# A change to a kernel

A Trainium2 kernel in raw Bass. Each change is traced through the code before it is run; then its result is given, and at the end why.

## The inputs

From the reference program:

~~~python
D_MODEL = 1024
BATCH = 1
SEQ = 256
DEPTH = 1
MEM_LEN = 256
EPS = 1e-5
NEG = -1e30
RET_HEADS = 4
RET_DK = 64
RET_DV = 128
RET_CHUNK = 128
MOBA_HEADS = 8
MOBA_HD = 64
MOBA_BLOCK = 256
MOBA_TOPK = 3
MOBA_QCHUNK = 32
MEM_HEADS = 4
MEM_HD = 128
N_BRANCH = 3
N_EXPERTS = 32
TOP_K = 4
D_FF = D_MODEL
SWIGLU_LIMIT = 7.0
SWIGLU_ALPHA = 1.702
MOE_BLOCK = 256
RET_Q = RET_HEADS * RET_DK
RET_V = RET_HEADS * RET_DV
MOBA_W = MOBA_HEADS * MOBA_HD
MEM_W = MEM_HEADS * MEM_HD
IN_SPLITS = (RET_Q, RET_Q, RET_V, RET_V, MOBA_W, MOBA_W, MOBA_W, MEM_W, N_BRANCH * D_MODEL)
D_IN = sum(IN_SPLITS)
SPLIT_POINTS = tuple(int(v) for v in np.cumsum(IN_SPLITS)[:-1])
kernel_name = "hybrid_retention_moba_memory_moe"
_drawn_inputs = setup_inputs
def setup_inputs(seed: int = 0) -> dict:
    key = jax.random.key(seed)
    ks = jax.random.split(key, 24)
    f32 = jnp.float32
    def nrm(k, shape, fan_in):
        return jax.random.normal(k, shape, f32) * (fan_in ** -0.5)
    def gain(k, shape):
        return 1.0 + 0.02 * jax.random.normal(k, shape, f32)
    L = DEPTH
    return {
        "x": jax.random.normal(ks[0], (BATCH, SEQ, D_MODEL), f32),
        "mem": jax.random.normal(ks[1], (BATCH, MEM_LEN, D_MODEL), f32),
        "g_mix": gain(ks[2], (L, D_MODEL)),
        "w_in": nrm(ks[3], (L, D_MODEL, D_IN), D_MODEL),
        "b_gate": 0.01 * jax.random.normal(ks[4], (L, N_BRANCH * D_MODEL), f32),
        "g_ret_out": gain(ks[5], (L, RET_DV)),
        "g_moba_q": gain(ks[6], (L, MOBA_HD)),
        "g_moba_k": gain(ks[7], (L, MOBA_HD)),
        "g_mem": gain(ks[8], (L, D_MODEL)),
        "w_mem_kv": nrm(ks[9], (L, D_MODEL, 2 * MEM_W), D_MODEL),
        "g_mem_q": gain(ks[10], (L, MEM_HD)),
        "g_mem_k": gain(ks[11], (L, MEM_HD)),
        "w_br_ret": nrm(ks[12], (L, RET_V, D_MODEL), RET_V),
        "w_br_moba": nrm(ks[13], (L, MOBA_W, D_MODEL), MOBA_W),
        "w_br_mem": nrm(ks[14], (L, MEM_W, D_MODEL), MEM_W),
        "w_out": nrm(ks[15], (L, D_MODEL, D_MODEL), D_MODEL),
        "g_ffn": gain(ks[16], (L, D_MODEL)),
        "w_router": nrm(ks[17], (L, D_MODEL, N_EXPERTS), D_MODEL),
        "b_router": 0.01 * jax.random.normal(ks[18], (L, N_EXPERTS), f32),
        "w_mlp1": nrm(ks[19], (L, N_EXPERTS, D_MODEL, 2 * D_FF), D_MODEL),
        "b_mlp1": 0.01 * jax.random.normal(ks[20], (L, N_EXPERTS, 2 * D_FF), f32),
        "w_mlp2": nrm(ks[21], (L, N_EXPERTS, D_FF, D_MODEL), D_FF),
        "b_mlp2": 0.01 * jax.random.normal(ks[22], (L, N_EXPERTS, D_MODEL), f32),
    }
def setup_inputs(seed=0):
    import zlib
    import numpy as np
    out = dict(_drawn_inputs(seed))
    spreads = {}
    factors = {'b_gate': 3.87,
     'g_moba_q': 11.473,
     'g_moba_k': 2.851,
     'g_mem': 4.56,
     'g_mem_q': 2.995,
     'g_mem_k': 2.812,
     'b_mlp1': 21.599,
     'b_mlp2': 24.789,
     'g_ret_out': 5.028,
     'b_router': 3.814,
     'g_ffn': 2.829}
    for name, (base, spread) in spreads.items():
        noise = np.random.default_rng([zlib.crc32(name.encode()), seed]).standard_normal(out[name].shape)
        drawn = base * np.exp(spread * noise) if base else spread * noise
        out[name] = __import__('jax').numpy.asarray(drawn.astype(out[name].dtype))
    for name, factor in factors.items():
        out[name] = (out[name] * factor).astype(out[name].dtype)
    return out
~~~

## The kernel

This version passes the check below. Parts that the changes do not touch are left out, as marked.

~~~python
import concourse.bass as bass
from concourse import mybir
from contextlib import ExitStack
F32 = mybir.dt.float32
F32R = mybir.dt.float32r
I32 = mybir.dt.int32
U32 = mybir.dt.uint32
ALU = mybir.AluOpType
ACT = mybir.ActivationFunctionType
AX = mybir.AxisListType
P = 128
S = 256
TT = S // P
D = 1024
KC = D // P
# ... lines 16 to 19 left out
NE = 32
# ... lines 21 to 23 left out
SL = 64
# ... lines 25 to 29 left out
BRANCH_ORDER = [(n, br) for n in range(2) for br in ("moba", "ret", "mem")]
# ... lines 31 to 35 left out
UNITS = [(g, hk) for g, (_, kc) in enumerate(GROUPS) for hk in range(kc // 4)]
N_MIX = len(UNITS)
# ... lines 38 to 40 left out
SPLIT_UNITS = [m for m, (g, _) in enumerate(UNITS) if GROUPS[g][0] not in NATIVE_GROUPS]
# ... lines 42 to 46 left out
W1U, W2U = 8, 4
IU = W1U + W2U
Q_GROUPS = ["rqk", "mq", "mk", "cq", "ck"]
# ... lines 50 to 54 left out
        units = [m for m in SPLIT_UNITS if UNITS[m][0] == g]
# ... lines 56 to 100 left out
LATE = [("cnt",), ("off",), ("tabT",), ("tab",)] + [("b2", t, n) for t in range(TT) for n in range(2)]
END = IU
LATE_PE = {(0, 2): [("tab",)], (0, END): LATE[4:6], (1, 0): [LATE[6]], (1, 1): [LATE[7]]}
LATE_DVE = {(0, 0): [("tab",)], (0, END): LATE[4:6], (1, 0): LATE[6:8]}
# ... lines 105 to 143 left out
def build(nc, a, out):
    ctx = ExitStack()
    with ctx:
        def sem(name):
            return ctx.enter_context(nc.semaphore(name))
        def sb(name, shape, dt=F32, scope=ctx):
            return scope.enter_context(nc.sbuf_tensor(name, shape, dt))
        first = ExitStack()
# ... lines 152 to 154 left out
        first = ExitStack()
# ... lines 156 to 158 left out
        X = sb("X", [P, TT, D])
        first = ExitStack()
# ... lines 161 to 163 left out
        first = ExitStack()
        mTl = sb("mTl", [P, KC, S], F32R, scope=first)
        first.close()
        hx = sb("hx", [P, TT, D])
        first = ExitStack()
        mTh = sb("mTh", [P, KC, S], F32R, scope=first)
        first.close()
        mT = sb("mT", [P, KC, S])
        misc = sb("misc", [P, MISC])
        ident, before, ones, slotn = (misc[:, i * P:(i + 1) * P] for i in range(4))
# ... lines 174 to 197 left out
        MG = sb("MG", [P, TT, NE])
        rt = sb("rt", [NE, 96])
        selw = sb("selw", [NE, 2, MAX_ITEMS])
        tabT = sb("tabT", [NE, 2, S])
        PG = sb("PG", [P, 2, TT, MAX_ITEMS])
        posi, gi = PG[:, 0, :, :], PG[:, 1, :, :]
# ... lines 204 to 213 left out
        V = {g: sb(f"V_{g}", [P, TT, 512], scope=mix) for g in ("rv", "cv", "mv", "rg")}
# ... lines 215 to 217 left out
        PT = [PTs[:, i * 512:(i + 1) * 512] for i in range(4)]
# ... lines 219 to 225 left out
        sq = gates[:, 0, 0:D]
        rgs = mem[:, 1, :].rearrange("p (t n) -> p t n", t=TT)
        tmp = V["rv"]
        hTf = PTs[:, :].rearrange("p (k s) -> p k s", s=S)
        y = hx
# ... lines 231 to 233 left out
        first = ExitStack()
        mix_hi.append(sb(f"mix_hi{MIX_HL}", [P, 2048], F32R, scope=first))
        first.close()
        hi_raw.append(sb(f"hi_raw{MIX_HL}", [P, 2048]))
# ... lines 238 to 255 stand in the diff
        banks = [PS[:, i * 512:(i + 1) * 512] for i in range(8)]
        pair = [PS[:, i * 1024:(i + 1) * 1024].rearrange("p (t n) -> p t n", t=TT) for i in range(2)]
        def bank(key):
            return banks[4 + TASKS[key] % 4]
        raw_in = [sem(f"raw_in{i}") for i in range(MIX_RING)]
        ring_in = [sem(f"ring_in{i}") for i in range(IU)]
        x_half = [sem(f"x_half{t}") for t in range(TT)]
        mem_in, const_in, table_in, bcast_in, b1_in, b2_in = (sem(n) for n in ("mem_in", "const_in", "table_in", "bcast_in", "b1_in", "b2_in"))
        unit_used = sem("unit_used")
# ... lines 265 to 275 left out
        y_done = sem("y_done")
        x2_done = sem("x2_done")
        silu_done = sem("silu_done")
        xt_done = sem("xt_done")
        row0_done, logits_done = sem("row0_done"), sem("logits_done")
# ... lines 281 to 287 stand in the diff
        bias_in = [sem(f"bias_in{i}") for i in range(2)]
        rout = sem("rout")
        rexp = sem("rexp")
# ... lines 291 to 300 stand in the diff
        yc = sem("yc")
        sc_pe, sc_add = sem("sc_pe"), sem("sc_add")
        out_dma = sem("out_dma")
# ... lines 304 to 307 left out
        def mix_high_part(m):
            return mix_hi[HI_SLOT[SPLIT_UNITS.index(m)]]
        def in_sbuf(eng, key):
            n = TASKS[key]
            eng.wait_ge(bank_read[n % 4], n // 4 + 1)
        def late_in_sbuf(eng, key):
# ... lines 314 to 324 stand in the diff
        block = ctx.enter_context(nc.Block())
        @block.sync
        def _(sp):
            for t in range(TT):
                sp.dma_start(X[:, t, :], a["x"][0, t * P:(t + 1) * P, :]).then_inc(x_half[t], 16)
# ... lines 330 to 340 left out
            for m, (g, hk) in enumerate(UNITS):
                if m >= MIX_RING:
                    sp.wait_ge(unit_used, m - MIX_RING + 1)
                sp.dma_start(raw[m % MIX_RING][:, :].rearrange("p (k n) -> p k n", k=4),
                             mixer_source(g, hk)).then_inc(raw_in[m % MIX_RING], 16)
                if m == 1:
                    sp.dma_start(mem[:, :, :], a["mem"].rearrange("o (t p) d -> p (o t) d", p=P)).then_inc(mem_in, 16)
            def mixer_left(u):
                if u == 0:
                    sp.wait_ge(silu_done, 2)
                elif u <= 3:
                    sp.wait_ge(unit_used, UNITS_DONE[GI["out0"] - 1])
                elif u == 4:
                    sp.wait_ge(y_done, 4)
                elif u <= 8:
# ... lines 356 to 381 stand in the diff
            n_items = number_of_items(sp)
            with sp.Fori(2, n_items) as j:
                load_w1(j, expert(j))
# ... lines 385 to 391 stand in the diff
        def _(pool):
            def load_router(pool):
                pool.dma_start(gffn[:, :], a["g_ffn"][0:1, :].to_broadcast([P, D])).then_inc(bcast_in, 16)
                pool.dma_start(brt[:, :], a["b_router"][0:1, :].to_broadcast([P, NE])).then_inc(bcast_in, 16)
                pool.dma_start(wr[:, :, :], a["w_router"][0].rearrange("(k p) e -> p k e", p=P)).then_inc(bcast_in, 16)
            pool.wait_ge(unit_used, 4)
# ... lines 398 to 408 left out
            pool.memset(b1s[64:P, :].bitcast(F32), 0.0).then_inc(zeroed, 1)
            pool.wait_ge(silu_done, 2)
            pool.wait_ge(y_done, 4)
# ... lines 412 to 422 stand in the diff
            act.dma_start(gains[:, :], a["gains"]).then_inc(const_in, 16)
            def roots(name, count, n):
                i = NORMS.index(name)
# ... lines 426 to 428 left out
                act.activation(stat[:, 1, 16 * i:16 * i + count], stat[:, 0, 16 * i:16 * i + count], ACT.Sqrt,
                               bias=eps, scale=1.0 / n).then_inc(sd_done, 1)
            def row_squares(name, src):
                i = NORMS.index(name)
# ... lines 433 to 440 left out
            def mix_high(m):
                k = SPLIT_UNITS.index(m)
                act.wait_ge(raw_in[m % MIX_RING], 16 * (m // MIX_RING + 1))
                if HI_LAST[k] is not None:
                    act.wait_ge(unit_used, SPLIT_UNITS[HI_LAST[k]] + 1)
# ... lines 446 to 448 left out
                act.activation(mix_high_part(m)[:, :], raw[m % MIX_RING][:, :], ACT.Copy).then_inc(wh_done, 1)
# ... lines 450 to 462 left out
            for step in STEPS:
# ... lines 464 to 493 left out
                else:
# ... lines 495 to 513 left out
                    elif kind == "pT":
# ... lines 515 to 519 left out
                        act.activation(PT[h % 4][:, 0:n], b[:, 0:n], ACT.Copy).then_inc(read_sem(key), 1)
# ... lines 521 to 525 left out
                    elif kind == "yT":
                        n, t = key[1:]
                        act.wait_ge(task_done, TASKS[key] + 1)
                        act.activation(hTh[:, 4 * n:4 * n + 4, t * P:(t + 1) * P], b.rearrange("p (c s) -> p c s", s=P),
                                       ACT.Copy).then_inc(part_high, 1)
                    elif kind == "xT":
                        t, kk = key[1:]
                        act.wait_ge(task_done, TASKS[key] + 1)
                        if t == 0:
                            for c in range(4):
                                ins = act.activation(mT[:, 4 * kk + c, t * P:(t + 1) * P], b[:, c * P:(c + 1) * P], ACT.Copy,
                                                     scale=fcol[:, 4 * kk + c:4 * kk + c + 1])
                            ins.then_inc(read_sem(key), 1)
                        if (t, kk) == (1, 1):
# ... lines 540 to 548 stand in the diff
                            act.activation(e4[:, t, :], v8[:, t, 0:4], ACT.Exp, bias=nv[:, t:t + 1],
                                           accum_out=se[:, t:t + 1]).then_inc(rexp, 1)
# ... lines 551 to 555 left out
                if step == ("group", "br_mem1"):
                    load_table(ACT.Sqrt, 1)
                    act.wait_ge(b1_in, 32)
                    act.activation(b1s[0:64, :], b1raw, ACT.Copy).then_inc(b1h, 1)
                for n, t in {("half", "out0"): [(0, 0), (0, 1)], ("group", "out1"): [(1, 0)], ("half", "out1"): [(1, 1)]}.get(step, []):
                    act.wait_ge(x2_done, TT * n + t + 1)
# ... lines 562 to 605 stand in the diff
                ins.then_inc(s, 1)
                dve.wait_ge(s, value)
            def reciprocal_roots(name, count):
                i = NORMS.index(name)
                dve.wait_ge(sd_done, i + 1)
                linked(dve.reciprocal(stat[:, 2, 16 * i:16 * i + count], stat[:, 1, 16 * i:16 * i + count]), rs_done, i + 1)
                return stat[:, 2, 16 * i:16 * i + count]
            def row_norm(i, src, dst):
                r = reciprocal_roots(NORMS[i], TT)
                for t in range(TT):
# ... lines 616 to 622 stand in the diff
                k = SPLIT_UNITS.index(m)
                dve.wait_ge(wh_done, k + 1)
                dve.tensor_tensor(rest[m % MIX_RING][:, :], raw[m % MIX_RING][:, :], mix_high_part(m)[:, :].bitcast(F32), ALU.subtract)\
                    .then_inc(wl_done, 1)
            dve.memset(spare[:, :], 1.0).then_inc(warm, 1)
            row_norm(0, X, hx)
            dve.wait_ge(const_in, 16 * N_CONST)
            for step in STEPS:
# ... lines 631 to 633 left out
                if step[0] in ("group", "half"):
# ... lines 635 to 644 left out
                    if g == "rqk":
                        dve.wait_ge(unit_used, UNITS_DONE[GI[g]])
                        dve.tensor_copy(tq[0][:, :, :], P2).then_inc(free, 1)
                    elif g in ("mq", "mk", "cq", "ck"):
# ... lines 649 to 651 left out
                        dve.tensor_reduce(stat[:, 0, 16 * i:16 * i + TT * heads], sq.rearrange("p (g d) -> p g d", d=hd),
                                          AX.X, ALU.add).then_inc(ss_done, 1)
# ... lines 654 to 673 left out
                    elif g.startswith("br_"):
# ... lines 675 to 682 left out
                        else:
                            linked(dve.tensor_tensor(tmp[:, :, :], P2, gates[:, :, col:col + 512], ALU.mult), free, GI[g] // 2 + 1)
                            k = 2 * n + (br == BRANCH_ORDER[-1][1]) + 1
                            if k % 2:
                                first = f"br_{BRANCH_ORDER[0][1]}{n}"
                                dve.wait_ge(pair_sem(first), GI[first] // 2 + 1)
                            linked(dve.tensor_tensor(y[:, :, half], y[:, :, half], tmp[:, :, :], ALU.add), y_done, k)
                    elif g.startswith("out"):
                        n = int(g[-1])
                        half = slice(512 * n, 512 * n + 512)
                        rows = {("half", "out0"): [0, 1], ("group", "out1"): [0], ("half", "out1"): [1]}.get(step, [])
# ... lines 694 to 806 left out
                elif kind == "pos":
# ... lines 808 to 818 left out
                    dve.tensor_scalar(nv[:, :], v8[:, :, 0], -1.0, None, ALU.mult).then_inc(rout, 1)
                    dve.wait_ge(rout, RI["mi1"])
                    linked(dve.tensor_copy(i8f[:, :, :], i8[:, :, :]), rout, RI["if"])
                    for t in range(TT):
                        dve.tensor_tensor(oh[:, t, :, :], iota32.rearrange("p (o e) -> p o e", o=1).to_broadcast([P, 4, NE]),
                                          i8f[:, t, 0:4].rearrange("p (k o) -> p k o", o=1).to_broadcast([P, 4, NE]),
                                          ALU.is_equal).then_inc(rout, 1)
                    dve.wait_ge(rout, RI["oh1"])
                    for t in range(TT):
                        dve.tensor_reduce(MG[:, t, :], oh[:, t, :, :].rearrange("p k e -> p e k"), AX.X, ALU.add).then_inc(rout, 1)
                    dve.wait_ge(task_done, TASKS[key] + 1)
                    dve.scalar_tensor_tensor(posm, b[:, 0:TT * NE].rearrange("p (t e) -> p t e", t=TT), 1.0,
                                             MG[:, :, :], ALU.add, ALU.mult).then_inc(done, 1)
                    in_sbuf(dve, key)
                    dve.tensor_scalar(posm, posm, -1.0, None, ALU.add).then_inc(rout, 1)
# ... lines 834 to 839 left out
                    linked(dve.tensor_tensor(e4[:, :, :], e4[:, :, :],
                                             se[:, TT:2 * TT].rearrange("p (t o) -> p t o", o=1).to_broadcast([P, TT, 4]), ALU.mult),
                           rout, RI["w4"])
                    for t in range(TT):
                        dve.tensor_tensor(ohw[:, t, :, :], oh[:, t, :, :],
                                          e4[:, t, :].rearrange("p (k o) -> p k o", o=1).to_broadcast([P, 4, NE]),
                                          ALU.mult).then_inc(rout, 1)
                    dve.wait_ge(rout, RI["ow1"])
                    for t in range(TT):
# ... lines 849 to 859 stand in the diff
                if kind == "cnt":
                    dve.wait_ge(late_done, LATE.index(key) + 1)
                    dve.tensor_copy(rt[:, 0:1], b[0:NE, 0:1]).then_inc(done, 1)
                    late_in_sbuf(dve, key)
                    dve.wait_ge(rout, RI["g1"])
                    linked(dve.tensor_scalar(rt[:, 1:4], thresholds[0:NE, :], rt[:, 0:1], None, ALU.is_lt), rout, RI["g3"])
                    linked(dve.tensor_reduce(rt[:, 4:5], rt[:, 1:4], AX.X, ALU.add), rout, RI["n"])
                elif kind == "tabT":
                    dve.wait_ge(late_done, LATE.index(key) + 1)
                    dve.tensor_copy(tabT[:, :, :], b[0:NE, :].rearrange("p (a s) -> p a s", a=2)).then_inc(done, 1)
                elif kind == "off":
                    dve.wait_ge(late_done, LATE.index(key) + 1)
                    linked(dve.tensor_copy(rt[:, 5:6], b[0:NE, 0:1]), rout, RI["off"])
                    dve.tensor_copy(items[0:1, MAX_ITEMS:MAX_ITEMS + 1], b[0:1, 2:3]).then_inc(done, 1)
                    linked(dve.tensor_scalar(rt[:, 6:9], iota32[0:NE, 0:3], rt[:, 5:6], None, ALU.add), rout, RI["offr"])
                    sel = [rt[:, 16 + 16 * r:32 + 16 * r] for r in range(3)]
                    for r in range(3):
                        dve.tensor_scalar(sel[r], iota32[0:NE, 0:16], rt[:, 6 + r:7 + r], rt[:, 1 + r:2 + r], ALU.is_equal, ALU.mult)\
                            .then_inc(rout, 1)
                    dve.wait_ge(rout, RI["s3"])
                    linked(dve.tensor_tensor(selw[:, 0, NE:], sel[0], sel[1], ALU.add), rout, RI["t1"])
                    linked(dve.tensor_tensor(selw[:, 0, NE:], selw[:, 0, NE:], sel[2], ALU.add), rout, RI["t2"])
                    linked(dve.scalar_tensor_tensor(selw[:, 1, NE:], sel[1], 2.0, sel[0], ALU.mult, ALU.add), rout, RI["u1"])
                    linked(dve.scalar_tensor_tensor(selw[:, 1, NE:], sel[2], 3.0, selw[:, 1, NE:], ALU.mult, ALU.add), rout, RI["u2"])
                    dve.tensor_scalar(selw[:, 1, NE:], selw[:, 1, NE:], -float(SL), None, ALU.mult).then_inc(rout, 1)
                    dve.tensor_copy(selw[:, 0, 0:NE], ident[0:NE, 0:NE]).then_inc(rout, 1)
                    dve.memset(selw[:, 1, 0:NE], 0.0).then_inc(rout, 1)
                elif kind == "tab":
                    dve.wait_ge(late_done, LATE.index(key) + 1)
                    m = MAX_ITEMS - NE
                    dve.tensor_copy(posi[:, :, NE:], b[:, 0:2 * m].rearrange("p (t j) -> p t j", t=TT)).then_inc(rout, 1)
                    dve.tensor_copy(gi[:, :, NE:], b[:, 2 * m:4 * m].rearrange("p (t j) -> p t j", t=TT)).then_inc(rout, 1)
                    dve.tensor_copy(bsel[:, NE:], b[0:64, 4 * m:5 * m]).then_inc(rout, 1)
                    dve.tensor_copy(items[0:1, 0:NE], iota32[0:1, :]).then_inc(rout, 1)
                    dve.tensor_copy(items[0:1, NE:MAX_ITEMS], b[0:1, 5 * m:6 * m]).then_inc(done, 1)
                elif kind == "b2":
                    t, n = key[1:]
# ... lines 897 to 914 stand in the diff
                dve.wait_ge(swi, 4 * j + 2)
# ... lines 916 to 926 stand in the diff
            dve.wait_ge(rout, RI["bsel"])
            body(1)
# ... lines 929 to 943 stand in the diff
                for _ in range(count):
                    pe.transpose(pair[GI["out1"] % 2][:, 0, 0:P], ident, ident)
            unit = 0
            for step in STEPS:
                if step[0] == "split":
                    continue
                if step[0] in ("group", "half"):
# ... lines 951 to 970 left out
                    units = list(range(kc // 4))
# ... lines 972 to 976 left out
                    for t, hk in order:
# ... lines 978 to 983 left out
                        for kk in range(4):
                            k = 4 * hk + kk
                            rows = slice(t * P, (t + 1) * P)
                            if g in NATIVE_GROUPS:
                                mm = pe.matmul(pair[gi_ % 2][:, t, :], src[:, k, rows], w[:, kk, :], start=(k == 0), stop=(k == kc - 1))
                            else:
# ... lines 990 to 993 left out
                                mm = pe.matmul(pair[gi_ % 2][:, t, :], parts[1][:, k, rows], wh, start=False, stop=(k == kc - 1))
# ... lines 995 to 1005 left out
                def transposes(src, rows=P, blocks=4):
                    for c in range(blocks):
                        mm = pe.transpose(b[0:P, c * P:(c + 1) * P], src(c), ident)
                    return mm
                if kind == "hT":
# ... lines 1011 to 1013 left out
                    mm = transposes(lambda c: (hx, mem)[s][:, t, (4 * kk + c) * P:(4 * kk + c + 1) * P])
                elif kind == "qT":
                    g, t = key[1:]
                    pe.wait_ge(pair_sem(g), GI[g] // 2 + 1)
                    mm = transposes(lambda c: tq[Q_GROUPS.index(g) % 2][:, t, c * P:(c + 1) * P])
# ... lines 1019 to 1048 left out
                elif kind == "pT":
# ... lines 1050 to 1052 left out
                    mm = transposes(lambda c: probs[h % 4][:, order[c][0] * S + order[c][1] * P:order[c][0] * S + (order[c][1] + 1) * P],
                                    blocks=len(order))
                elif kind == "pv":
# ... lines 1056 to 1061 left out
                    for c, (it, jt) in enumerate(order):
                        last = c + 1 == len(order) or order[c + 1][0] != it
                        mm = pe.matmul(b[:, it * hd:(it + 1) * hd], PT[h % 4][:, c * P:(c + 1) * P], V[vg][:, jt, hh * hd:(hh + 1) * hd],
                                       start=(jt == 0), stop=last)
                elif kind == "oT":
# ... lines 1067 to 1073 left out
                    mm = transposes(lambda c: o[br][:, t, c * P:(c + 1) * P])
                elif kind == "yT":
                    nn, t = key[1:]
                    pe.wait_ge(y_done, 2 * nn + 2)
                    mm = transposes(lambda c: y[:, t, nn * 512 + c * P:nn * 512 + (c + 1) * P])
                elif kind == "xT":
                    t, kk = key[1:]
                    pe.wait_ge(x2_done, TT * kk + t + 1)
                    mm = transposes(lambda c: X[:, t, (4 * kk + c) * P:(4 * kk + c + 1) * P])
                elif kind == "pos":
# ... lines 1084 to 1086 left out
                    mm = pe.matmul(b[:, NE:2 * NE], before, MG[:, 1, :], start=False, stop=True)
                mm.then_inc(task_done, 1)
                if key == ("xT", TT - 1, 1):
                    for kk in range(2):
                        for t in range(TT):
# ... lines 1092 to 1098 left out
                            if kk == 1:
                                lm.then_inc(logits_done, 1)
                    keep_warm(28)
            def late_task(key):
                kind, b, n = key[0], late_bank(key), LATE.index(key)
                if n >= 2:
                    pe.wait_ge(late_read[n % 2], n // 2)
                if kind == "cnt":
                    for t in range(TT):
                        mm = pe.matmul(b[0:NE, 0:1], MG[:, t, :], ones[:, 0:1], start=(t == 0), stop=(t == 1))
                elif kind == "tabT":
                    pe.wait_ge(rout, RI["g1"])
                    for t in range(TT):
                        pe.transpose(b[0:NE, t * P:(t + 1) * P], posm[:, t, :], ident)
                        mm = pe.transpose(b[0:NE, S + t * P:S + (t + 1) * P], G[:, t, :], ident)
                elif kind == "off":
                    pe.wait_ge(rout, RI["n"])
                    pe.matmul(b[0:NE, 0:1], before[0:NE, 0:NE], rt[:, 4:5], start=True, stop=True)
                    mm = pe.matmul(b[0:1, 2:3], ones[0:NE, 0:1], rt[:, 4:5], start=True, stop=True)
                elif kind == "tab":
                    pe.wait_ge(rout, RI["sz"])
                    late_in_sbuf(pe, ("tabT",))
                    m = MAX_ITEMS - NE
                    for t in range(TT):
                        rows = slice(t * P, (t + 1) * P)
                        pe.matmul(b[:, t * m:(t + 1) * m], tabT[:, 0, rows], selw[:, 0, NE:], start=True, stop=False)
                        pe.matmul(b[:, t * m:(t + 1) * m], ones[0:NE, :], selw[:, 1, NE:], start=False, stop=True)
                        pe.matmul(b[:, (2 + t) * m:(3 + t) * m], tabT[:, 1, rows], selw[:, 0, NE:], start=True, stop=True)
                    pe.matmul(b[0:64, 4 * m:5 * m], twice, selw[:, 0, NE:], start=True, stop=True)
                    mm = pe.matmul(b[0:1, 5 * m:6 * m], iotap[0:NE, :], selw[:, 0, NE:], start=True, stop=True)
                elif kind == "b2":
                    t, nn = key[1:]
                    pe.wait_ge(b2_in, 32)
                    mm = pe.matmul(b, tabT[:, 1, t * P:(t + 1) * P], b2s[:, nn * 512:nn * 512 + 512], start=True, stop=True)
# ... lines 1133 to 1252 stand in the diff
           w_br_mem, w_out, g_ffn, w_router, b_router, w_mlp1, b_mlp1, w_mlp2, b_mlp2):
    import numpy as np
    import concourse.bacc as bacc
# ... lines 1256 to 1259 left out
    cols = [arrays[n][0].reshape(KC, P).T for n in ("g_mix", "g_mem", "g_ffn")]
# ... lines 1261 to 1271 left out
~~~

## The check

Each version is built for the chip and then run in the instruction-level simulator with its race detector on. The run must end, and the outputs must be finite and agree with the reference within bounds. A version can fail by a data race, a semaphore race, a deadlock, NaN or inf, wrong values, a read of memory that it has not written, or a refusal by the build. The simulator fills memory that was never written with NaN and refuses most reads of bytes that still belong to an earlier tile.

## Change 1, to the kernel above

~~~diff
--- before.py
+++ after.py
@@ -238,18 +238,18 @@
         ring = [merge_raw[3]] + merge_raw[0:3] + [merge_raw[4]] + raw + hi_raw
         XG = sb("XG", [P, KC, SL])
         AT = sb("AT", [P, KC, SL])
-        Y, Y2 = sb("Y", [P, 512]), sb("Y2", [P, 512])
-        sb("unused", [P, 2048])
-        xth = sb("xth", [P, TT, D], F32R)
+        Y = sb("Y", [P, 512])
+        R = sb("R", [P, 512])
+        gate_raw = [sb(f"gate_raw{i}", [P, 2048]) for i in range(2)]
         b1s = sb("b1s", [P, FF2], F32R)
-        xtl = sb("xtl", [P, TT, D], F32R)
-        SG = sb("SG", [P, TT, 2 * SL], F32R)
+        prob_raw = sb("prob_raw", [P, 2048])
+        SG = sb("SG", [P, TT, SL])
         SS = sb("SS", [P, TT, 2 * SL])
         ST = sb("ST", [P, S])
-        SS2 = sb("SS2", [P, TT, 2 * SL])
-        STL = sb("STL", [P, 2 * S])
         BL = sb("BL", [P, 4, SL], F32R)
-        slotw = sb("slotw", [P, 1])
+        sb("b2_and_alibi", [P, 2048 + 1536 - 128 - 3 * 256])
+        low_raw = sb("low_raw", [P, 2048])
+        early = gate_raw + [prob_raw, low_raw, mT[:, :, :].rearrange("p k s -> p (k s)")]
         hview = hT[:, :, :].rearrange("p k s -> p (k s)")
         glu, lin, sig, act_t = (hview[:, i * 512:(i + 1) * 512] for i in range(4))
         PS = ctx.enter_context(nc.psum_tensor("PS", [P, 4096], F32))
@@ -281,7 +281,6 @@
         late_done = sem("late_done")
         late_read = [sem(f"late_read{i}") for i in range(2)]
         warm = sem("warm")
-        xh_done, xl_done = sem("xh_done"), sem("xl_done")
         wh_done, wl_done = sem("wh_done"), sem("wl_done")
         hTh_done, hTl_done = sem("hTh_done"), sem("hTl_done")
         part_high = sem("part_high")
@@ -291,10 +290,11 @@
         b1h, b1l = sem("b1h"), sem("b1l")
         zeroed = sem("zeroed")
         up_used, down_used = sem("up_used"), sem("down_used")
+        early_in = [sem(f"early_in{i}") for i in range(len(early))]
         sg_done = sem("sg_done")
         ss_mat = sem("ss_mat")
-        st_pe, st_act, slw = sem("st_pe"), sem("st_act"), sem("slw")
-        ga_pe, xg = sem("ga_pe"), sem("xg")
+        st_pe, st_act = sem("st_pe"), sem("st_act")
+        ga_pe, rows_act, xt_pe, xg = sem("ga_pe"), sem("rows_act"), sem("xt_pe"), sem("xg")
         swi = sem("swi")
         sgm = sem("sgm")
         tr_pe, at = sem("tr_pe"), sem("at")
@@ -314,11 +314,17 @@
             n = LATE.index(key)
             eng.wait_ge(late_read[n % 2], n // 2 + 1)
         def late_bank(key):
-            return banks[4 + LATE.index(key) % 2]
+            return banks[6 + LATE.index(key) % 2]
         def read_sem(key):
             return bank_read[TASKS[key] % 4]
         def pair_sem(g):
             return pair_free[GI[g] % 2]
+        def weight_tile(j, u):
+            if isinstance(j, int) and j == 1 and u < len(early):
+                return early[u], early_in[u], 16
+            return ring[u], ring_in[u], 16 * (j + 1 if isinstance(j, int) and j < 2 or u >= len(early) else j)
+        def scatter_bank(t, n):
+            return banks[(7, 3, 2, 6)[2 * t + n]]
         def number_of_items(eng):
             late_in_sbuf(eng, ("off",))
             return eng.value_load(items[0:1, MAX_ITEMS:MAX_ITEMS + 1], min_val=0, max_val=MAX_ITEMS - NE - 1) + NE
@@ -356,26 +362,43 @@
                     sp.wait_ge(unit_used, N_MIX - MIX_RING + (u - 5) + 1)
                 else:
                     sp.wait_ge(unit_used, max(m for m in SPLIT_UNITS if HI_SLOT[SPLIT_UNITS.index(m)] == u - 9) + 1)
+            def early_left(u):
+                if u <= 1:
+                    sp.wait_ge(y_done, 4)
+                elif u == 2:
+                    sp.wait_ge(b1l, 1)
+                elif u == 3:
+                    sp.wait_ge(unit_used, N_MIX)
+                else:
+                    sp.wait_ge(logits_done, TT)
             w1, w2 = a["w_mlp1"][0], a["w_mlp2"][0]
-            def load_w1(j, e):
-                for u in range(W1U):
+            def load_w1(j, e, units=range(W1U)):
+                for u in units:
                     if isinstance(j, int) and j == 0:
                         mixer_left(u)
+                    elif isinstance(j, int) and j == 1 and u < len(early):
+                        early_left(u)
+                    elif u < len(early):
+                        sp.wait_ge(up_used, W1U * (j - 2) + u + 1 if isinstance(j, int) else W1U * j - (2 * W1U - u - 1))
                     else:
                         sp.wait_ge(up_used, W1U * (j - 1) + u + 1)
-                    sp.dma_start(ring[u][:, :], w1[e, u * P:(u + 1) * P, :].rearrange("e p n -> p (e n)")).then_inc(ring_in[u], 16)
+                    tile, landed, _ = weight_tile(j, u)
+                    sp.dma_start(tile[:, :], w1[e, u * P:(u + 1) * P, :].rearrange("e p n -> p (e n)")).then_inc(landed, 16)
             def load_w2(j, e):
                 for v in range(W2U):
                     if isinstance(j, int) and j == 0:
                         mixer_left(W1U + v)
                     else:
                         sp.wait_ge(down_used, W2U * (j - 1) + v + 1)
-                    sp.dma_start(ring[W1U + v][:, :].rearrange("p (k n) -> p k n", k=2),
-                                 w2[e, 2 * v * P:(2 * v + 2) * P, :].rearrange("e (k p) n -> p (e k) n", p=P))\
-                        .then_inc(ring_in[W1U + v], 16)
-            load_w1(0, slice(0, 1))
-            load_w2(0, slice(0, 1))
-            load_w1(1, slice(1, 2))
+                    tile, landed, _ = weight_tile(j, W1U + v)
+                    sp.dma_start(tile[:, :].rearrange("p (k n) -> p k n", k=2),
+                                 w2[e, 2 * v * P:(2 * v + 2) * P, :].rearrange("e (k p) n -> p (e k) n", p=P)).then_inc(landed, 16)
+            first, second = slice(0, 1), slice(1, 2)
+            load_w1(0, first, range(5))
+            load_w1(1, second, range(3))
+            load_w1(0, first, range(5, W1U))
+            load_w2(0, first)
+            load_w1(1, second, range(3, W1U))
             def expert(j):
                 return bass.ds(sp.value_load(items[0:1, bass.ds(j, 1)], min_val=0, max_val=NE - 1), 1)
             late_in_sbuf(sp, ("tab",))
@@ -385,7 +408,7 @@
                 load_w2(j - 1, expert(j - 1))
             load_w2(n_items - 1, expert(n_items - 1))
             for i, (n, t) in enumerate([(n, t) for t in range(TT) for n in range(2)]):
-                sp.wait_ge(sc_add, 4 * (n_items - 2) + (i + 1))
+                sp.wait_ge(sc_add, 4 * (n_items - 1) + (i + 1))
                 sp.dma_start(out[0, t * P:(t + 1) * P, 512 * n:512 * n + 512], X[:, t, 512 * n:512 * n + 512]).then_inc(out_dma, 16)
             sp.wait_ge(out_dma, 16 * 4)
         @block.gpsimd
@@ -412,11 +435,6 @@
             pool.wait_ge(b1l, 1)
             pool.wait_ge(zeroed, 1)
             pool.memset(BL[:, :].bitcast(F32), 0.0).then_inc(zeroed, 1)
-            for t in range(TT):
-                pool.wait_ge(xh_done, t + 1)
-                if t:
-                    pool.wait_ge(xl_done, t)
-                pool.tensor_tensor(xtl[:, t, :], hx[:, t, :], xth[:, t, :].bitcast(F32), ALU.subtract).then_inc(xl_done, 1)
         @block.scalar
         def _(act):
             act.dma_start(misc[:, :], a["misc"]).then_inc(const_in, 16)
@@ -540,9 +558,6 @@
                             act.wait_ge(ss_done, sum(SUMS))
                             roots("x2", TT, D)
                             load_table(ACT.Exp, 2)
-                            for i in range(TT):
-                                act.wait_ge(xt_done, i + 1)
-                                act.activation(xth[:, i, :], hx[:, i, :], ACT.Copy).then_inc(xh_done, 1)
                     elif kind == "pos":
                         act.wait_ge(rout, RI["nv"])
                         for t in range(TT):
@@ -562,44 +577,36 @@
                     act.wait_ge(sq_done, sum(SQUARES[:-1]) + TT * n + t)
                     act.activation(y[:, t, 512 * n:512 * n + 512], X[:, t, 512 * n:512 * n + 512], ACT.Square,
                                    accum_out=stat[:, 1, 8 + TT * n + t:9 + TT * n + t]).then_inc(sq_done, 1)
-            def gathered(i):
+            def gathered_rows(i):
                 act.wait_ge(ga_pe, i + 1)
-                act.activation(XG[:, :, :], banks[6].rearrange("p (k s) -> p k s", s=SL), ACT.Copy).then_inc(xg, 1)
+                act.activation(R[:, :], banks[3], ACT.Copy).then_inc(rows_act, 1)
             def output_rows(i):
                 act.wait_ge(down_used, W2U * (i + 1))
                 act.activation(Y[:, :], banks[2], ACT.Copy).then_inc(yc, 1)
             def scatter_matrix(i):
-                act.activation(ST[:, :], banks[7][:, 0:S], ACT.Copy).then_inc(st_act, 1)
+                act.wait_ge(st_pe, i + 1)
+                act.activation(ST[:, :], banks[6][:, 0:S], ACT.Copy).then_inc(st_act, 1)
             def activations(j):
                 act.wait_ge(tr_pe, j + 1)
                 act.activation(AT[:, :, :].rearrange("p (h c) s -> p h c s", h=2),
-                               banks[3].rearrange("p (c h s) -> p h c s", h=2, s=SL), ACT.Copy).then_inc(at, 1)
+                               banks[5].rearrange("p (c h s) -> p h c s", h=2, s=SL), ACT.Copy).then_inc(at, 1)
             def body(j):
-                later = not isinstance(j, int)
-                if later:
-                    output_rows(j - 2)
-                act.wait_ge(st_pe, j + 1)
-                if later:
-                    scatter_matrix(j - 2)
-                if later or j >= 1:
-                    act.wait_ge(swi, 4 * j)
-                act.activation(slotw[:, :], banks[7][:, S:S + 1], ACT.Copy).then_inc(slw, 1)
+                later = not isinstance(j, int) or j >= 1
                 act.wait_ge(swi, 4 * j + 1)
                 act.activation(sig, glu, ACT.Sigmoid, scale=ALPHA).then_inc(sgm, 1)
-                gathered(j + 1)
+                gathered_rows(j + 1)
+                if later:
+                    output_rows(j - 1)
+                    scatter_matrix(j - 1)
                 activations(j)
-            gathered(0)
+            gathered_rows(0)
             body(0)
             body(1)
             n_items = number_of_items(act)
             with act.Fori(2, n_items) as j:
                 body(j)
-            j = n_items
-            output_rows(j - 2)
-            act.wait_ge(st_pe, j + 1)
-            act.activation(STL[:, :], banks[7], ACT.Copy).then_inc(st_act, 1)
-            act.wait_ge(down_used, W2U * j)
-            act.activation(Y2[:, :], banks[0], ACT.Copy).then_inc(yc, 1)
+            scatter_matrix(n_items - 1)
+            output_rows(n_items - 1)
         @block.vector
         def _(dve):
             def linked(ins, s, value):
@@ -616,7 +623,7 @@
                     dve.tensor_scalar(dst[:, t, :], src[:, t, :], r[:, t:t + 1], None, ALU.mult).then_inc(hx_done, 1)
             def gather_matrix(i):
                 for t in range(TT):
-                    dve.tensor_scalar(SG[:, t, :], slotn, posi[:, t, bass.ds(i, 1)], None, ALU.is_equal).then_inc(sg_done, 1)
+                    dve.tensor_scalar(SG[:, t, :], slotn[:, 0:SL], posi[:, t, bass.ds(i, 1)], None, ALU.is_equal).then_inc(sg_done, 1)
                 dve.tensor_scalar(BL[0:64, 0:4:3, :], ones[0:64, 0:2 * SL].rearrange("p (a s) -> p a s", a=2), bsel[:, bass.ds(i, 1)],
                                   None, ALU.mult).then_inc(sg_done, 1)
             def mix_low(m):
@@ -849,11 +856,16 @@
                         dve.tensor_reduce(G[:, t, :], ohw[:, t, :, :].rearrange("p k e -> p e k"), AX.X, ALU.add).then_inc(rout, 1)
             def scatter_matrix(i):
                 for t in range(TT):
-                    dve.tensor_scalar(SS[:, t, :], slotn, posi[:, t, bass.ds(i, 1)], None, ALU.is_equal).then_inc(ss_mat, 1)
+                    dve.tensor_scalar(SS[:, t, :], slotn, posi[:, t, bass.ds(i, 1)], gi[:, t, bass.ds(i, 1)],
+                                      ALU.is_equal, ALU.mult).then_inc(ss_mat, 1)
+            def gathered(i):
+                dve.wait_ge(xt_pe, i + 1)
+                dve.tensor_copy(XG[:, :, :].rearrange("p (h c) s -> p h c s", h=2),
+                                banks[4].rearrange("p (c h s) -> p h c s", h=2, s=SL)).then_inc(xg, 1)
             def add(i, q):
                 t, n = q // 2, q % 2
                 dve.wait_ge(sc_pe, 4 * i + (q + 1))
-                dve.tensor_tensor(X[:, t, 512 * n:512 * n + 512], X[:, t, 512 * n:512 * n + 512], banks[4 + n], ALU.add)\
+                dve.tensor_tensor(X[:, t, 512 * n:512 * n + 512], X[:, t, 512 * n:512 * n + 512], scatter_bank(t, n), ALU.add)\
                     .then_inc(sc_add, 1)
             def late_task(key):
                 kind, b, done = key[0], late_bank(key), late_read[LATE.index(key) % 2]
@@ -897,18 +909,17 @@
                     dve.wait_ge(late_done, LATE.index(key) + 1)
                     dve.tensor_tensor(X[:, t, 512 * n:512 * n + 512], X[:, t, 512 * n:512 * n + 512], b, ALU.add).then_inc(done, 1)
             def body(j):
-                later = not isinstance(j, int)
-                if later:
-                    dve.wait_ge(st_pe, j)
-                    scatter_matrix(j - 2)
+                looped = not isinstance(j, int)
+                if looped:
+                    for q in range(4):
+                        add(j - 2, q)
                 else:
                     for key in LATE_DVE.get((j, 0), []):
                         late_task(key)
-                dve.wait_ge(st_pe, j + 1)
+                dve.wait_ge(up_used, W1U * j + 1)
+                if looped or j >= 1:
+                    scatter_matrix(j - 1)
                 gather_matrix(j + 1)
-                if later:
-                    for q in range(4):
-                        add(j - 2, q)
                 dve.wait_ge(up_used, W1U * (j + 1))
                 dve.tensor_scalar(glu, PS[:, 0:1024:2], LIMIT, None, ALU.min).then_inc(swi, 1)
                 dve.tensor_scalar(lin, PS[:, 1:1024:2], LIMIT, -LIMIT, ALU.min, ALU.max).then_inc(swi, 1)
@@ -916,11 +927,12 @@
                 dve.scalar_tensor_tensor(lin, lin, 1.0, glu, ALU.add, ALU.mult).then_inc(swi, 1)
                 dve.wait_ge(swi, 4 * j + 3)
                 dve.wait_ge(sgm, j + 1)
-                dve.wait_ge(slw, j + 1)
-                dve.scalar_tensor_tensor(act_t, lin, slotw[:, 0:1], sig, ALU.mult, ALU.mult).then_inc(swi, 1)
-                for key in [] if later else LATE_DVE.get((j, END), []):
+                dve.tensor_tensor(act_t, lin, sig, ALU.mult).then_inc(swi, 1)
+                for key in [] if looped else LATE_DVE.get((j, END), []):
                     late_task(key)
+                gathered(j + 1)
             late_task(("cnt",))
+            gathered(0)
             late_task(("off",))
             late_task(("tabT",))
             body(0)
@@ -929,15 +941,11 @@
             n_items = number_of_items(dve)
             with dve.Fori(2, n_items) as j:
                 body(j)
-            j = n_items
-            dve.wait_ge(st_pe, j)
-            scatter_matrix(j - 2)
-            for t in range(TT):
-                dve.tensor_scalar(SS2[:, t, :], slotn, posi[:, t, bass.ds(j - 1, 1)], None, ALU.is_equal).then_inc(ss_mat, 1)
-            for i, (n, t) in enumerate([(n, t) for t in range(TT) for n in range(2)]):
-                dve.wait_ge(sc_pe, 4 * (j - 2) + (i + 1))
-                dve.tensor_tensor(X[:, t, 512 * n:512 * n + 512], X[:, t, 512 * n:512 * n + 512], banks[3 + i], ALU.add)\
-                    .then_inc(sc_add, 1)
+            dve.wait_ge(st_pe, n_items - 1)
+            scatter_matrix(n_items - 1)
+            for i in (n_items - 2, n_items - 1):
+                for q in range(4):
+                    add(i, q)
         @block.tensor
         def _(pe):
             def keep_warm(count):
@@ -1133,120 +1141,105 @@
                 mm.then_inc(late_done, 1)
             def gather(i):
                 pe.wait_ge(sg_done, 3 * (i + 1))
-                if isinstance(i, int) and i == 0:
-                    pe.wait_ge(xl_done, TT)
-                for k in range(KC):
-                    for part, xt in enumerate((xth, xtl)):
-                        for t in range(TT):
-                            mm = pe.matmul(banks[6][:, k * SL:(k + 1) * SL], xt[:, t, k * P:(k + 1) * P], SG[:, t, 0:SL],
-                                           start=(part == 0 and t == 0), stop=(part == 1 and t == 1))
+                for t in range(TT):
+                    for n in range(2):
+                        mm = pe.matmul(banks[3][n * SL:(n + 1) * SL, :], SG[:, t, :], hx[:, t, n * 512:(n + 1) * 512],
+                                       start=(t == 0), stop=(t == 1))
                 mm.then_inc(ga_pe, 1)
-            def biases(j):
+            def token_transposes(i):
+                pe.wait_ge(rows_act, i + 1)
+                for c in range(4):
+                    mm = pe.transpose(banks[4][:, c * P:(c + 1) * P], R[:, c * P:(c + 1) * P], ident)
+                mm.then_inc(xt_pe, 1)
+            def biases(i):
                 for n in range(2):
                     pe.matmul(banks[n], BL[:, 0:2, :].rearrange("p a s -> p (a s)"), b1s[:, n * 512:(n + 1) * 512],
                               start=True, stop=False)
                     pe.matmul(banks[n], BL[:, 2:4, :].rearrange("p a s -> p (a s)"), b1s[:, D + n * 512:D + (n + 1) * 512],
                               start=False, stop=False)
             def up(j, u):
-                pe.wait_ge(ring_in[u], 16 * (j + 1))
+                tile, landed, count = weight_tile(j, u)
+                pe.wait_ge(landed, count)
                 for n in range(2):
                     for h in range(2):
                         mm = pe.matmul(PS[h * SL:(h + 1) * SL, n * 512:(n + 1) * 512], XG[:, u, :],
-                                       ring[u][:, h * D + n * 512:h * D + (n + 1) * 512], start=False, stop=(u == W1U - 1))
+                                       tile[:, h * D + n * 512:h * D + (n + 1) * 512], start=False, stop=(u == W1U - 1))
                 mm.then_inc(up_used, 1)
-            def down(j, v, out):
-                pe.wait_ge(ring_in[W1U + v], 16 * (j + 1))
+            def down(j, v):
+                tile, landed, count = weight_tile(j, W1U + v)
+                pe.wait_ge(landed, count)
                 for c in range(2):
                     for n in range(2):
-                        mm = pe.matmul(out[n * SL:(n + 1) * SL, :], AT[:, 2 * v + c, :],
-                                       ring[W1U + v][:, c * D + n * 512:c * D + (n + 1) * 512],
+                        mm = pe.matmul(banks[2][n * SL:(n + 1) * SL, :], AT[:, 2 * v + c, :],
+                                       tile[:, c * D + n * 512:c * D + (n + 1) * 512],
                                        start=(v == 0 and c == 0), stop=(v == W2U - 1 and c == 1))
                 mm.then_inc(down_used, 1)
-            def scatter(i, t):
-                if t:
-                    pe.wait_ge(sc_add, 4 * i + 2)
-                for n in range(2):
-                    rows = slice(n * SL, (n + 1) * SL)
-                    pe.matmul(banks[4 + n], ST[rows, t * P:(t + 1) * P], Y[rows, :], start=True, stop=True).then_inc(sc_pe, 1)
+            def scatter_transposes(i):
+                pe.wait_ge(ss_mat, 2 * (i + 1))
+                for t in range(TT):
+                    mm = pe.transpose(banks[6][:, t * P:(t + 1) * P], SS[:, t, :], ident)
+                mm.then_inc(st_pe, 1)
+            def scatter(i):
+                pe.wait_ge(yc, i + 1)
+                pe.wait_ge(st_act, i + 1)
+                for t in range(TT):
+                    for n in range(2):
+                        rows = slice(n * SL, (n + 1) * SL)
+                        pe.matmul(scatter_bank(t, n), ST[rows, t * P:(t + 1) * P], Y[rows, :], start=True, stop=True).then_inc(sc_pe, 1)
             def body(j):
-                later = not isinstance(j, int)
+                looped = not isinstance(j, int)
+                later = looped or j >= 1
                 pe.wait_ge(xg, j + 1)
-                if later or j >= 1:
-                    pe.wait_ge(swi, 4 * j - 2)
-                biases(j)
                 for u in range(W1U):
                     up(j, u)
-                    for key in [] if later else LATE_PE.get((j, u), []):
+                    for key in [] if looped else LATE_PE.get((j, u), []):
                         late_task(key)
-                    if u == 2:
-                        if later:
-                            pe.wait_ge(ss_mat, 2 * (j - 1))
-                            for t in range(TT):
-                                pe.transpose(banks[7][:, t * P:(t + 1) * P], SS[:, t, :], ident)
-                        for t in range(TT):
-                            mm = pe.matmul(banks[7][:, S:S + 1], SG[:, t, :].bitcast(F32), gi[:, t, bass.ds(j, 1)],
-                                           start=(t == 0), stop=(t == 1))
-                        mm.then_inc(st_pe, 1)
-                    if later and u == 4:
-                        pe.wait_ge(yc, j - 1)
-                        pe.wait_ge(st_act, j - 1)
-                        scatter(j - 2, 0)
-                    if later and u == 6:
-                        scatter(j - 2, 1)
-                pe.wait_ge(slw, j + 1)
-                if later:
+                if looped:
                     pe.wait_ge(sc_add, 4 * (j - 1))
                 gather(j + 1)
-                if not later:
+                if not looped:
                     for key in LATE_PE.get((j, END), []):
                         late_task(key)
                     if j == 1:
                         for key in LATE[-2:]:
                             late_in_sbuf(pe, key)
-                if later or j >= 1:
+                if later:
                     pe.wait_ge(at, j)
                     for v in range(W2U):
-                        down(j - 1, v, banks[2])
+                        down(j - 1, v)
+                    scatter_transposes(j - 1)
+                token_transposes(j + 1)
                 pe.wait_ge(swi, 4 * (j + 1))
                 for c in range(4):
-                    mm = pe.transpose(banks[3][:, c * P:(c + 1) * P], act_t[:, c * P:(c + 1) * P], ident)
+                    mm = pe.transpose(banks[5][:, c * P:(c + 1) * P], act_t[:, c * P:(c + 1) * P], ident)
                 mm.then_inc(tr_pe, 1)
-            pe.wait_ge(xh_done, TT)
+                biases(j + 1)
+                if later:
+                    scatter(j - 1)
+            pe.wait_ge(xt_done, TT)
             for n in range(N_TASKS - 4, N_TASKS):
                 pe.wait_ge(bank_read[n % 4], n // 4 + 1)
             late_task(("cnt",))
             keep_warm(6)
             gather(0)
-            late_task(("off",))
-            late_task(("tabT",))
+            token_transposes(0)
             pe.wait_ge(b1h, 1)
             pe.wait_ge(b1l, 1)
             pe.wait_ge(zeroed, 2)
+            biases(0)
+            late_task(("off",))
+            late_task(("tabT",))
             body(0)
             body(1)
             n_items = number_of_items(pe)
             with pe.Fori(2, n_items) as j:
                 body(j)
-            j = n_items
-            pe.wait_ge(xg, j + 1)
-            pe.wait_ge(ss_mat, 2 * j)
-            for i, matrix in enumerate((SS, SS2)):
-                for t in range(TT):
-                    mm = pe.transpose(banks[7][:, i * S + t * P:i * S + (t + 1) * P], matrix[:, t, :], ident)
-            mm.then_inc(st_pe, 1)
-            pe.wait_ge(at, j)
+            pe.wait_ge(sc_add, 4 * (n_items - 1))
+            scatter_transposes(n_items - 1)
+            pe.wait_ge(at, n_items)
             for v in range(W2U):
-                down(j - 1, v, banks[0])
-            pe.wait_ge(yc, j - 1)
-            pe.wait_ge(st_act, j - 1)
-            quarters = [(n, t) for t in range(TT) for n in range(2)]
-            for i, (n, t) in enumerate(quarters):
-                rows = slice(n * SL, (n + 1) * SL)
-                pe.matmul(banks[3 + i], STL[rows, t * P:(t + 1) * P], Y[rows, :], start=True, stop=False)
-            pe.wait_ge(yc, j)
-            for i, (n, t) in enumerate(quarters):
-                rows = slice(n * SL, (n + 1) * SL)
-                pe.matmul(banks[3 + i], STL[rows, S + t * P:S + (t + 1) * P], Y2[rows, :], start=False, stop=True).then_inc(sc_pe, 1)
+                down(n_items - 1, v)
+            scatter(n_items - 1)
 NAMES = ["x", "mem", "g_mix", "w_in", "b_gate", "g_ret_out", "g_moba_q", "g_moba_k", "g_mem", "w_mem_kv", "g_mem_q", "g_mem_k",
          "w_br_ret", "w_br_moba", "w_br_mem", "w_out", "g_ffn", "w_router", "b_router", "w_mlp1", "b_mlp1", "w_mlp2", "b_mlp2"]
 def kernel(x, mem, g_mix, w_in, b_gate, g_ret_out, g_moba_q, g_moba_k, g_mem, w_mem_kv, g_mem_q, g_mem_k, w_br_ret, w_br_moba,
~~~

### Trace

1. Inventory, in diff order.
- Buffers: `Y2`, `xth`, `xtl`, `SS2`, `STL`, `slotw` go. `R`, `gate_raw` (2), `prob_raw` and `low_raw` come, and `early` has 5 tiles (the fifth is `mT`). `SG` becomes [P, 2, 64] F32.
- Semaphores: `xh_done`, `xl_done`, `slw` go; `early_in`, `rows_act`, `xt_pe` come.
- `late_bank` moves from banks 4/5 to 6/7; `weight_tile` and `scatter_bank` (7, 3, 2, 6) are new.
- SP: `early_left`, new waits in `load_w1`, new prologue order, and an output wait of `4 * (n_items - 1)`.
- Pool loses the `xtl` subtract; ACT loses the `xth` copy.
- ACT: `gathered_rows` (bank 3 to `R`), `output_rows` (bank 2), `scatter_matrix` (bank 6), `activations` (bank 5).
- DVE: the gate value is folded into `SS`; `gathered` copies bank 4 to `XG`; the adds move to the start of the body; the tail changes.
- PE: row gather into bank 3, token transposes into bank 4, biases one item ahead, scatter one item behind, a new tail.

2. Layout. Old `b1s` starts 512*4 + 2048 + 2048 = 6144 floats after `XG`; new `b1s` starts 2048 + 2*2048 = 6144, the same place. New tiles after it are 2048, 128, 256, 256, 256, 2688 and 2048, ending at 15872 floats. What lies beneath them in the mixer phase is left out, so this part is not judged.

3. Does row gathering accumulate correctly? `banks[3][n*SL:(n+1)*SL, :]` takes `SG[:, t, :]` as [128, 64] and `hx` as [128, 512]. The order is t0n0 start, t0n1 start, t1n0, t1n1. The two starts clear quadrants 0-1 and 2-3 respectively. The Trainium skill, on PSUM, says a start clears the bank only on the quadrants written, so neither group harms the other. Both operands are F32.

4. First item: can the new chain block? PE: `late_task(("cnt",))`, `gather(0)`, then `token_transposes(0)` waits `rows_act` 1. ACT `gathered_rows(0)` waits only `ga_pe` 1. DVE does `cnt`, then `gathered(0)` waits `xt_pe` 1. Only then does it do `off` and `tabT`, which PE issues after `biases(0)`. No cycle appears. The call that builds `SG` for item 0 is left out.

5. Banks 6 and 7. Late tasks 4 and 6 use bank 6, 5 and 7 use bank 7. In `body(1)` PE does `late_in_sbuf` for the last two before `scatter_transposes(0)` writes bank 6 and `scatter(0)` writes 7 and 6. Bank 6 is also emptied by ACT first, since `scatter` waits `st_act` i+1. Bank 2 waits `yc`, and bank 3 was emptied before `token_transposes` through `rows_act`.

6. Reuse in a middle trip, j = 5. DVE runs `add(3, q)`. PE waits `sc_add` 4*4 = 16, which is adds of items 0 to 3, and then overwrites bank 3 by `gather(6)` and bank 2 by `down(4, v)`. `scatter(3)` finished in `body(4)`, so DVE can reach 16 without PE moving on. At j = 2 the value is 4, adds of item 0. The tail waits `4 * (n_items - 1)`, which `add(n_items - 2, q)` supplies after DVE's `st_pe` wait of n_items - 1, reached in the last body. No deadlock.

7. `SG`, `BL` and `SS` overwrites: DVE waits `up_used` 8j + 1 first. The matmul carrying it follows `gather(j)`, `biases(j)` and `scatter_transposes(j-2)` in PE order; the Trainium skill says matmuls complete in program order. `biases(j+1)` comes after `gather(j+1)`, which waited `sg_done` 3(j+2), and after `swi` 4(j+1), which covers the reads of banks 0 and 1.

8. Arrival counts for `ring_in[u]`, u < 5. Item 0 uses `ring[u]`, count 16. Item 1 uses `early[u]`, count 16 on `early_in`. Item 2 returns to the ring: the count is `16 * j` = 32, its second load. Item 3 gives 48, its third. For u >= 5 the count is 16(j+1), one load per item. These counts agree with the loads issued.

9. Free-slot waits on SP, same u < 5. The wait is `W1U * j - (2 * W1U - u - 1)`, that is 8(j-2) + u + 1.
- j = 2: u + 1, so `up(0, u)` is done. The previous user of `ring[u]` is item 0. Correct.
- j = 3, u = 0: 8 + 1 = 9, so `up(1, 0)` is done. But `weight_tile` sends every loop item to `ring[u]`, as only `isinstance(j, int) and j == 1` picks `early`. The previous user is item 2, whose read `up(2, 0)` raises `up_used` to 17. The wait is eight short.
- j = 10, u = 4: 69, which is `up(8, 4)`; item 9 reads the slot at 77.

10. Could another SP wait close it? Before `load_w1(3, ...)` SP executes `load_w1(2, ...)`, whose last wait is 8 + 7 + 1 = 16, all of item 1. `load_w2(1, ...)` then waits `down_used` 1 to 4, the downs of item 0. Those are in `body(1)`, before `up(2, 0)` in PE order. `expert(3)` reads a table fixed earlier. Nothing waits for `up_used` 17 or for `ring_in[0]` 32. The DMA for item 3 may therefore write `ring[0]` while `up(2, 0)` still has to read it. `n_items` is at least 32, so trip 3 always runs.

11. The same gap leaves the two DMAs for items 2 and 3 on `ring_in[0]` unordered. The Trainium skill, on DMA, says two DMAs in flight sharing one semaphore can satisfy a wait before the first has fully landed, and that queue order does not order writes. So PE's wait for 32 is also doubtful. The overwrite of the tile comes before the later increments, so the memory conflict is the more direct fault.

12. Remaining places. `early_left(4)` waits `logits_done` 2 before overwriting `mT`, and the logits matmuls supply exactly two increments. `early_left(0)` and `(1)` wait `y_done` 4, after the last product reading `gates`. The output wait at i = 3 is 4(n_items - 1) + 4, the final total. The order (n, t) used by SP for its four stores differs from DVE's q = 2t + n, but SP's list has t outermost and n inner, so the two match.

13. Weighing. The ring-slot wait at step 9 is missing its order from trip j = 3 on, on every schedule; the semaphore sharing is a consequence. Wrong values would follow only if the overwrite came first in time. The forecast is a data race on `ring[0]` to `ring[4]` between SP's load for item j and PE's `up(j-1, u)`.

Verdict before the run: it fails with a data race (chance of passing: 4 in 100).

### Result

The version failed with a data race.

~~~text
RaceCondition: Single-core race (core 0)
WRITE(merge_raw3) without proper synchronization with prior op WRITE(merge_raw3) that updates ring_in0 to 32, but this WRITE only waited on ring_in0 >= 16. Both are SDMA packets (numbered per (queue, engine) ring, over the whole run, in the order their producers registered them): prior is packets on HWDGE queue of SP (qSPDynamicHW) engines 0,1,2,3,4,5,6,7,8,9,10,11,12,13,14,15 (#63 on engine 0); current is packets on HWDGE queue of SP (qSPDynamicHW) engines 0,1,2,3,4,5,6,7,8,9,10,11,12,13,14,15 (#75 on engine 0): same ring (engine 0), but no packet from #63 up to (not including) #75 carries DM [cut]
Prior Instruction I-209 :  SP DMACopy out=[dt.float32@merge_raw3_set:[[2048, 128], [1, 2048]], R64[SP_bcreg0_lo:SP_bcreg0_hi]] in=[dt.float32@in_w_mlp1_set:R[SP_tmp_207][[2048, 128], [1, 2048]], R64[SP_bcreg0_lo:SP_bcreg0_hi]] queue=qSPDynamicHW mode=Copy oob_is_err=True cce_op=AluOpType.bypass single_packet=False ant_dge_precooked=True  update:S[ring_in0]+=16
Current Instruction I-209 :  SP DMACopy out=[dt.float32@merge_raw3_set:[[2048, 128], [1, 2048]], R64[SP_bcreg0_lo:SP_bcreg0_hi]] in=[dt.float32@in_w_mlp1_set:R[SP_tmp_207][[2048, 128], [1, 2048]], R64[SP_bcreg0_lo:SP_bcreg0_hi]] queue=qSPDynamicHW mode=Copy oob_is_err=True cce_op=AluOpType.bypass single_packet=False ant_dge_precooked=True  update:S[ring_in0]+=16
~~~

## Trying a fix

Steps 9 to 11 found this: the prior write, #63 on engine 0, is item 2's load raising ring_in0 to 32; current #75 is item 3's load into merge_raw3. Its up_used 9 proves only ring_in0 >= 16. The message's tail is cut.

~~~diff
--- before.py
+++ after.py
@@ -379,6 +379,4 @@
                     elif isinstance(j, int) and j == 1 and u < len(early):
                         early_left(u)
-                    elif u < len(early):
-                        sp.wait_ge(up_used, W1U * (j - 2) + u + 1 if isinstance(j, int) else W1U * j - (2 * W1U - u - 1))
                     else:
                         sp.wait_ge(up_used, W1U * (j - 1) + u + 1)
~~~

Item 3 now waits for up_used 17, raised by up(2, 0) after it waited for ring_in0 32, so both the old load and its read are ordered before the overwrite. Item 2 waits for up(1, u), stricter than its slot needs, but item 1's w1 loads, which up(1, u) reads, are already issued, so no cycle forms. Arrival counts and space stay unchanged. The printed tail and bank handovers recount correctly; a fault hidden in later trips or left-out lines remains the risk. Chance of passing: 88 in 100.

The patched version passed the check.

The pass confirms that the reuse wait was the fault, and it shows no second one behind it; the patched version was not run on a chip. This is a cure: from item 3 on the wait is exactly the read of the slot's last user. Item 2 waits for `up(1, u)` although `up(0, u)` already frees its slot, so that part of the change's look-ahead is given up. A separate wait for item 2 alone would keep it.

## Why change 1 failed

The deciding rule is the completion-semaphore rule of the Trainium skill's DMA page: a DMA's data is known to have landed only once its full increment has arrived, and sharing a queue does not order two writes. Before the change `W1U * (j - 1) + u + 1` protected these lines: it counted PE's read of the item just before, and PE had waited for that item's load first.

A chip is exposed too: the writes of two DMAs on one queue are not ordered, and the load can replace weights not yet read.

The trace in hindsight. Step 9 decided it with 9 against the needed 17, and step 10 found no other SP wait that closes the gap.

Step 11 named the reported pair, the loads of items 2 and 3 on `ring_in[0]`. Steps 11 and 13 ranked the overwrite against `up(j-1, u)` first; the message reports write against write, from the same missing wait.

Step 12 is false where it says the SP store order "differs from DVE's q = 2t + n": both run t outermost and n inner, as its own sentence ends by saying.

Step 2 left the overlay open, and the left-out layout also bears on step 12's remark about `gates`. The patched version keeps those lines, so its pass clears them in the simulator. The shared-semaphore doubt of step 11 is gone there, since item 3 waits for 17.

To carry over. When the first items of a ring use other buffers, recompute for each trip which item last held the slot; a wait with a longer reuse distance that fits the first loop trip does not protect later trips whose slot was held more recently.
